# A change to a kernel

A Trainium2 kernel in Tile. Each change is traced through the code before it is run; then its result is given, and at the end why.

## The inputs

From the reference program:

~~~python
D_MODEL = 1024
BATCH = 1
SEQ = 1024
DEPTH = 1
N_HEADS = 8
N_KV_HEADS = 2
HEAD_DIM = 64
Q_WIDTH = N_HEADS * HEAD_DIM
KV_WIDTH = N_KV_HEADS * HEAD_DIM
ROPE_THETA = 500000.0
ROT_FRACTION = 4
IDX_HEADS = 8
IDX_DIM = 64
IDXQ_WIDTH = IDX_HEADS * IDX_DIM
TOPK_MAX = 256
Q_BLOCK = 128
CONV_DIM = 512
CONV_WIDTH = 3
N_BRANCHES = 2
IN_SPLIT_SIZES = (Q_WIDTH, KV_WIDTH, KV_WIDTH, IDXQ_WIDTH, IDX_DIM, IDX_HEADS,
                  CONV_DIM, CONV_DIM, CONV_DIM, N_BRANCHES * D_MODEL)
IN_WIDTH = Q_WIDTH + 2 * KV_WIDTH + IDXQ_WIDTH + IDX_DIM + IDX_HEADS + 3 * CONV_DIM + N_BRANCHES * D_MODEL
N_GROUPS = 4
EXPERTS_PER_GROUP = 8
N_EXPERTS = N_GROUPS * EXPERTS_PER_GROUP
EXPERT_TOPK = 2
D_EXPERT = 512
EXPERT_BLOCK = 128
LN_EPS = 1e-5
DEEPNORM_ALPHA = (2 * DEPTH) ** 0.25
DEEPNORM_BETA = (8 * DEPTH) ** -0.25
kernel_name = "hybrid_dsa_shortconv_hmoe_block"
_drawn_inputs = setup_inputs
def setup_inputs(seed: int = 0) -> dict:
    key = jax.random.key(seed)
    ks = jax.random.split(key, 20)
    nrm = jax.random.normal
    L = DEPTH
    v_lo = Q_WIDTH + KV_WIDTH
    v_hi = v_lo + KV_WIDTH
    w_in = nrm(ks[1], (L, D_MODEL, IN_WIDTH), jnp.float32) * D_MODEL ** -0.5
    w_in = w_in.at[:, :, v_lo:v_hi].multiply(DEEPNORM_BETA)
    return {
        "x": nrm(ks[0], (BATCH, SEQ, D_MODEL), jnp.float32),
        "w_in": w_in,
        "gate_bias": 0.01 * nrm(ks[2], (L, N_BRANCHES * D_MODEL), jnp.float32),
        "w_attn_up": nrm(ks[3], (L, Q_WIDTH, D_MODEL), jnp.float32) * Q_WIDTH ** -0.5 * DEEPNORM_BETA,
        "w_conv_up": nrm(ks[4], (L, CONV_DIM, D_MODEL), jnp.float32) * CONV_DIM ** -0.5 * DEEPNORM_BETA,
        "conv_w": nrm(ks[5], (L, CONV_WIDTH, CONV_DIM), jnp.float32) * CONV_WIDTH ** -0.5,
        "w_out": nrm(ks[6], (L, D_MODEL, D_MODEL), jnp.float32) * D_MODEL ** -0.5 * DEEPNORM_BETA,
        "ln1_g": 1.0 + 0.02 * nrm(ks[7], (L, D_MODEL), jnp.float32),
        "ln1_b": 0.02 * nrm(ks[8], (L, D_MODEL), jnp.float32),
        "router_group_w": nrm(ks[9], (L, D_MODEL, N_GROUPS), jnp.float32) * D_MODEL ** -0.5,
        "router_group_b": 0.01 * nrm(ks[10], (L, N_GROUPS), jnp.float32),
        "router_expert_w": nrm(ks[11], (L, N_GROUPS, D_MODEL, EXPERTS_PER_GROUP), jnp.float32) * D_MODEL ** -0.5,
        "router_expert_b": 0.01 * nrm(ks[12], (L, N_GROUPS, EXPERTS_PER_GROUP), jnp.float32),
        "w_gate_e": nrm(ks[13], (L, N_EXPERTS, D_MODEL, D_EXPERT), jnp.float32) * D_MODEL ** -0.5,
        "w_up_e": nrm(ks[14], (L, N_EXPERTS, D_MODEL, D_EXPERT), jnp.float32) * D_MODEL ** -0.5,
        "w_down_e": nrm(ks[15], (L, N_EXPERTS, D_EXPERT, D_MODEL), jnp.float32) * D_EXPERT ** -0.5 * DEEPNORM_BETA,
        "ln2_g": 1.0 + 0.02 * nrm(ks[16], (L, D_MODEL), jnp.float32),
        "ln2_b": 0.02 * nrm(ks[17], (L, D_MODEL), jnp.float32),
    }
def setup_inputs(seed=0):
    import zlib
    import numpy as np
    out = dict(_drawn_inputs(seed))
    spreads = {}
    factors = {'gate_bias': 41.528,
     'w_attn_up': 3.267,
     'router_group_b': 8.0,
     'router_expert_b': 21.19,
     'ln2_g': 8.152,
     'ln2_b': 8.206}
    for name, (base, spread) in spreads.items():
        noise = np.random.default_rng([zlib.crc32(name.encode()), seed]).standard_normal(out[name].shape)
        drawn = base * np.exp(spread * noise) if base else spread * noise
        out[name] = __import__('jax').numpy.asarray(drawn.astype(out[name].dtype))
    for name, factor in factors.items():
        out[name] = (out[name] * factor).astype(out[name].dtype)
    return out
~~~

## The kernel

This version passes the check below. Parts that the changes do not touch are left out, as marked.

~~~python
import math
from contextlib import ExitStack, contextmanager
import numpy as np
import concourse.bass as bass
import concourse.tile as tile
from concourse import mybir
F32 = mybir.dt.float32
F32R = mybir.dt.float32r
I16 = mybir.dt.int16
U16 = mybir.dt.uint16
I32 = mybir.dt.int32
AF = mybir.ActivationFunctionType
OP = mybir.AluOpType
AX = mybir.AxisListType
P = 128
S = 1024
D = 1024
KT = D // P
NB = S // P
NH = 8
HD = 64
NE = 32
DE = 512
TOPK = 256
LN_EPS = 1e-5
ALPHA = 2.0 ** 0.25
NEG = -1.0e30
NOVF = 15
QUOTA = {"w": 5, "c": 8, "a": 3, "g": 3}
LATE = 20000
AHEAD = 2
BATCH = 6
SPARE = (5, 6, 11, 16, 21, 26)
SPAGES = 8
PREFETCH = 6
FINE = 10
ORDER = (2, 3, 6, 7, 0, 1, 4, 5)
EARLY_OUT = 5
OUT_STEP = 2
SIG = 2
ATH = 1
OHB = 8
LO0 = 2
ATAG = "c"
OUT_AT = 3
NT = 3
LAST = 4
DVE_NORM = (7,)
POOL_NORM = ()
FAST = ()
FINISH = {8: (5, 7), 9: (6,), 10: ()}
YTAG = {29: "aa", 30: "ac", 31: "cw"}
MINFILL = 400.
MINFILL0 = 800.
FILLEND = 32
ET = mybir.EngineType
class PageList:
    def __init__(self, pages):
        self.pages = pages
    def __getitem__(self, key):
        return self.pages[key[1] // 2][:, key[1] % 2]
def build(tc, I, out):
    nc = tc.nc
    es = ExitStack()
    PSUM = bass.MemoryType.PSUM
    const = es.enter_context(tc.tile_pool(name="const", bufs=1))
    dram = es.enter_context(tc.tile_pool(name="dram", bufs=1, space=bass.MemoryType.DRAM))
    ot_d = dram.tile([P, 4, S], F32, name="ot_d")
    qn_d = dram.tile([S, 512], F32, name="qn_d")
    ga_d = dram.tile([8, P, S], F32, name="ga_d")
    gc_d = dram.tile([8, P, S], F32, name="gc_d")
    h1_d = dram.tile([S, D], F32, name="h1_d")
    y_d = dram.tile([S, D], F32, name="y_d")
    def iota(shape, pattern, base, mult, name, pool=None):
        t = (pool or const).tile(shape, F32, name=name)
        nc.gpsimd.iota(t, pattern=pattern, base=base, channel_multiplier=mult,
                       allow_small_or_imprecise_dtypes=True)
        return t
    diff = iota([P, P], [[1, P]], 0, -1, "diff")
    ident = const.tile([P, P], F32, name="ident")
    nc.vector.tensor_scalar(ident, diff, 0.0, None, op0=OP.is_equal)
    identr = const.tile([P, P], F32R, name="identr")
    nc.vector.tensor_copy(identr, ident)
    bias01 = const.tile([P, 2 * P], F32, name="bias01")
    nc.vector.memset(bias01, 0.0)
    nc.vector.tensor_scalar(bias01[:, P:], diff, 0.0, NEG, op0=OP.is_gt, op1=OP.mult)
    wis = const.tile([P, NB, 8], F32, name="wis")
    big = es.enter_context(tc.tile_pool(name="big", bufs=4))
    pg = es.enter_context(tc.tile_pool(name="pg", bufs=1))
    def page(name, shape=(P, 1024), dt=F32, tag="w"):
        return pg.tile(list(shape), dt, name=name, tag=tag, bufs=QUOTA[tag])
    def prio(offset):
        @contextmanager
        def g():
            tc.cur_priority += offset
            yield
            tc.cur_priority -= offset
        return g()
    def chunk(name, shape, dt=F32R):
        return big.tile(list(shape), dt, name=name, tag="er")
    def part(name, shape, tag, bufs, dt=F32, pool=None):
        return (pool or kv).tile(list(shape), dt, name=name, tag=tag, bufs=bufs)
    exps = {}
    def split(src, hi, lo, hi_eng="act", lo_eng="dve"):
        if hi_eng == "act":
            exps["last"] = nc.scalar.activation(hi, src, AF.Copy).ins
        else:
            nc.vector.tensor_copy(hi, src)
        eng = nc.vector if lo_eng == "dve" else nc.gpsimd
        eng.tensor_tensor(lo, src, hi.bitcast(F32), op=OP.subtract)
    def load_split(src, r, h, l, lo_eng="dve"):
        nc.sync.dma_start(r, src)
        split(r, h, l, lo_eng=lo_eng)
    def mm3(ps, sh, sl, mh, ml, start, stop):
        nc.tensor.matmul(ps, sh, mh, start=start, stop=False)
        nc.tensor.matmul(ps, sh, ml, start=False, stop=False)
        return nc.tensor.matmul(ps, sl, mh, start=False, stop=stop).ins
    dp = ExitStack()
    ps = dp.enter_context(tc.tile_pool(name="ps", bufs=2, space=PSUM))
    def psf(name, shape=(P, 512), tag="f", dt=F32):
        return ps.tile(list(shape), dt, name=name, tag=tag, bufs={"f": 2, "l": 3, "tr": 2, "pv": 1}[tag])
    d0 = ExitStack()
    kv = d0.enter_context(tc.tile_pool(name="kv", bufs=1))
    def load_pair(name, i, cols, tag, w, rtag="w"):
        r = page("wr", [P, 2, cols], tag=rtag)
        h = page("wh", [P, 2, cols], F32R, tag)
        l = page("wl", [P, 2, cols], F32R, tag)
        load_split(I[name][:, 2 * i:2 * i + 2], r, h, l)
        w[0].extend((h[:, 0], h[:, 1]))
        w[1].extend((l[:, 0], l[:, 1]))
# ... lines 131 to 143 left out
    cosb = const.tile([P, NB, 16], F32, name="cosb")
    nc.sync.dma_start(cosb, I["rope"][0])
    sinb = const.tile([P, NB, 16], F32, name="sinb")
    nc.sync.dma_start(sinb, I["rope"][1])
    gbias = const.tile([P, 16], F32, name="gbias")
    nc.sync.dma_start(gbias, I["gate_bias"])
    cw = const.tile([P, 4, 3], F32, name="cw")
    nc.sync.dma_start(cw, I["conv_w"])
    kT = kv.tile([P, 3, S], F32R, name="kT")
    kiT = [page("kiT", dt=F32R, tag="g") for _ in range(2)]
    vhl = kv.tile([P, NB, 2, P], F32R, name="vhl")
    def load_nat(name, cols, tags):
        w = [], []
        for i in range(4):
            load_pair(name, i, cols, tags[i], w, "wg"[i % 2])
        return w
    def proj_nat(w, cols, t):
        p = psf("pj")
        for k in range(KT):
            mm3(p[:, :cols], xh[k][:, t * P:(t + 1) * P], xl[k][:, t * P:(t + 1) * P], w[0][k], w[1][k],
                k == 0, k == KT - 1)
        return p
    def rope(n, t, heads):
        c = cosb[:, t, :][:, None, :].to_broadcast([P, heads, 16])
        s0 = sinb[:, t, 0:8][:, None, :].to_broadcast([P, heads, 8])
        s1 = sinb[:, t, 8:16][:, None, :].to_broadcast([P, heads, 8])
        a = kv.tile([P, 8, 16], F32, name="ropea", tag="ropea", bufs=1)
        b = kv.tile([P, 8, 16], F32, name="ropeb", tag="ropeb", bufs=1)
        a, b = a[:, :heads], b[:, :heads]
        nc.gpsimd.tensor_tensor(b[:, :, 0:8], n[:, :, 8:16], s0, op=OP.mult)
        nc.gpsimd.tensor_tensor(b[:, :, 8:16], n[:, :, 0:8], s1, op=OP.mult)
        nc.gpsimd.tensor_tensor(a, n[:, :, 0:16], c, op=OP.mult)
        nc.gpsimd.tensor_tensor(n[:, :, 0:16], a, b, op=OP.add)
    def stack(n, flip=0):
        st = page("st", [P, NH, 2, HD], F32R, "a")
        n3 = n.rearrange("p (h d) -> p h d", h=NH)
        for a, h0, h1 in ((0, 0, NH - flip), (1, NH - flip, NH)):
            if h1 > h0:
                nc.vector.tensor_copy(st[:, h0:h1, a], n3[:, h0:h1])
                nc.gpsimd.tensor_tensor(st[:, h0:h1, 1 - a], n3[:, h0:h1], st[:, h0:h1, a].bitcast(F32),
                                        op=OP.subtract)
        return st
    def stack_T(st, qT, half):
        tr = psf("tr", (P, 4, P), "tr", F32R)
        for h in range(4):
            nc.tensor.transpose(tr[:, h], st[:, 4 * half + h].rearrange("p a d -> p (a d)"), identr)
        nc.scalar.activation(qT[:, 4 * half:4 * half + 4], tr, AF.Copy)
# ... lines 191 to 204 left out
        st = page("kst", [P, 5, P], F32R, "a")
# ... lines 206 to 212 left out
        tr = psf("tr", (P, 4, P), "tr", F32R)
# ... lines 214 to 217 left out
        tr = psf("tr", (P, 4, P), "tr", F32R)
# ... lines 219 to 222 left out
    for t in range(2, NB):
# ... lines 224 to 227 left out
        st = stack(qn)
        qT = page("qiT", [P, NH, P], F32R, "a")
        for half in range(2):
            stack_T(st, qT, half)
        L = (t + 1) * P
        sc = kv.tile([P, L], F32, name=f"score{t}")
# ... lines 234 to 255 left out
    junk = kv.tile([P, S], U16, name="junk")
    keys = kv.tile([P, 18 * P], U16, name="keys")
    def topk(blocks):
        ng = len(blocks)
        V = nc.vector
        def tmp(name, dt=F32):
            return const.tile([P, ng], dt, name=f"{name}{blocks[0]}")
        cnt, acc, neg, sg, off, need = [tmp(n) for n in ("cnt", "acc", "neg", "sg", "off", "need")]
        hi, lo, msk = [tmp(n, I32) for n in ("thi", "tlo", "msk")]
        L = [(t + 1) * P for t in blocks]
        key = [keys[:, sum(L[:i]):sum(L[:i + 1])] for i in range(ng)]
        def count(op, dt, c, o):
            for i in range(ng):
                V.tensor_scalar(junk[:, :L[i]], key[i].bitcast(dt), c[:, i:i + 1], None, op0=op, op1=OP.add,
                                accum_out=o[:, i:i + 1])
        def descend(name, base, dt, above=None):
            c = tmp(name)
            V.memset(c, base + 32768.0)
            for bit in range(15, -1, -1):
                count(OP.is_ge, dt, c, cnt)
                if above is not None:
                    V.tensor_tensor(cnt, cnt, above, op=OP.add)
                step = float(1 << bit)
                V.tensor_scalar(acc, cnt, TOPK - 0.5, step, op0=OP.is_ge, op1=OP.mult)
                V.scalar_tensor_tensor(c, acc, -step / 2 if bit else -1.0, c, op0=OP.add, op1=OP.add)
            return c
# ... lines 282 to 287 left out
        above = tmp("above")
        count(OP.is_gt, I16, th, above)
        V.tensor_scalar(neg, th, 0.0, None, op0=OP.is_lt)
        V.tensor_scalar(sg, neg, -2.0, 1.0, op0=OP.mult, op1=OP.add)
        V.tensor_scalar(off, neg, 65535.0, None, op0=OP.mult)
# ... lines 293 to 299 left out
        V.tensor_scalar(msk, neg, 32767.0, None, op0=OP.mult)
        V.tensor_tensor(hi, hi, msk, op=OP.bitwise_xor)
        V.tensor_scalar(hi, hi, 16, None, op0=OP.logical_shift_left)
        V.tensor_tensor(tl, tl, sg, op=OP.mult)
        V.tensor_tensor(lo, tl, off, op=OP.add)
        V.tensor_tensor(hi, hi, lo, op=OP.bitwise_or)
        for i, t in enumerate(blocks):
            s = score[t]
            T = hi.bitcast(F32)[:, i:i + 1]
# ... lines 309 to 316 left out
    def load_col(j, rtag="a"):
        r = page("cr", [P, KT, P], tag=rtag)
        h = page("ch", [P, KT, P], F32R)
        l = page("cl", [P, KT, P], F32R)
        load_split(I["w_ct"][j], r, h, l, "pool")
        return h, l
    def proj_col(j, use):
        h, l = load_col(j)
        for n in range(2):
            c = slice(n * 512, n * 512 + 512)
            p = psf("pc")
            for k in range(KT):
                mm3(p, h[:, k], l[:, k], xh[k][:, c], xl[k][:, c], k == 0, k == KT - 1)
            use(p, c)
    def load_up(name, j, late=False):
        w = page("uw", [P, 2, 4, P], F32R)
        r = page("ur", [P, 4, P], tag="a") if late else part("ur", [P, 4, P], "u", 2)
        load_split(I[name][j], r, w[:, 0], w[:, 1], "pool")
        return w
    convh, convl = [], []
    conv_y = {}
    def conv_in(i):
        cc = page("cc", tag="g")
        proj_col(3 * i, lambda p, c: nc.scalar.activation(cc[:, c], p, AF.Copy))
        proj_col(3 * i + 1, lambda p, c: nc.vector.tensor_tensor(cc[:, c], p, cc[:, c], op=OP.mult))
        y = page("y", tag="g")
        nc.vector.tensor_scalar(y, cc, cw[:, i, 2:3], None, op0=OP.mult)
        nc.vector.scalar_tensor_tensor(y[:, 1:], cc[:, :S - 1], cw[:, i, 1:2], y[:, 1:], op0=OP.mult, op1=OP.add)
        nc.vector.scalar_tensor_tensor(y[:, 2:], cc[:, :S - 2], cw[:, i, 0:1], y[:, 2:], op0=OP.mult, op1=OP.add)
        conv_y[i] = y
    def conv_out(i):
        y = conv_y[i]
        h = page("convh", dt=F32R, tag="c")
        l = page("convl", dt=F32R, tag="c")
        def gated(p, c):
            nc.vector.tensor_tensor(y[:, c], p, y[:, c], op=OP.mult)
            split(y[:, c], h[:, c], l[:, c], lo_eng="pool")
        proj_col(3 * i + 2, gated)
        convh.append(h)
        convl.append(l)
    def up_half(uw, xh, xl, n, p):
        for k in range(4):
            yield mm3(p, uw[:, 0, k], uw[:, 1, k], xh(k), xl(k), k == 0, k == 3)
    def gconv_tile(j):
        uw = load_up("w_cu", j)
        g = page("g", tag="g")
        proj_col(12 + j, lambda p, c: nc.scalar.activation(g[:, c], p, AF.Sigmoid, bias=gbias[:, 8 + j:9 + j],
                                                           scale=1.0))
        for n in range(2):
            c = slice(n * 512, n * 512 + 512)
            p = psf("pu")
            for _ in up_half(uw, lambda k: convh[k][:, c], lambda k: convl[k][:, c], n, p):
                pass
            nc.vector.tensor_tensor(g[:, c], p, g[:, c], op=OP.mult)
        nc.sync.dma_start(gc_d[j], g)
# ... lines 372 to 386 left out
    def load_att(i, c, h, l, tag):
        load_split(ot_d[:, 2 * i:2 * i + 2, c], page("ar", [P, 2, 512], tag=tag)[:, :, :c.stop - c.start], h, l)
    def merge(n):
        for _ in range(2):
            mt.append(chunk("mt", [P, 8, 2, 256]))
        ah, al = att[n]
        c = slice(n * 512, n * 512 + 512)
        for j in range(8):
            uw = load_up("w_au", j, n == 1)
            gg = page("gg", [P, 2, 512], tag="g")
            nc.sync.dma_start(gg[:, 0], ga_d[j][:, c])
            ggs.append(nc.sync.dma_start(gg[:, 1], gc_d[j][:, c]).ins)
            p = psf("pu")
            for k, m in enumerate(up_half(uw, lambda k: ah[:, k], lambda k: al[:, k], n, p)):
                if k == SIG:
                    with tc.issue_after(exps["ph"]), tc.issue_after(exps["exp"]):
                        nc.scalar.activation(gg[:, 0], gg[:, 0], AF.Sigmoid, bias=gbias[:, j:j + 1], scale=1.0)
                if k == 3:
                    nc.vector.tensor_tensor(gg[:, 0], p, gg[:, 0], op=OP.mult)
                    nc.vector.tensor_tensor(gg[:, 1], gg[:, 0], gg[:, 1], op=OP.add)
                    for q in range(2):
                        split(gg[:, 1, q * 256:(q + 1) * 256], mt[2 * n + q][:, j, 0], mt[2 * n + q][:, j, 1])
                yield
# ... lines 410 to 417 left out
    def att_query(b):
        qn = part("aqn", [P, 512], "ah", 2)
        nc.sync.dma_start(qn, qn_d[b * P:(b + 1) * P, :])
        st = stack(qn, 4)
        qTs[b] = page("qT", [P, NH, P], F32R, "a")
        for half in range(2):
            yield 512
            stack_T(st, qTs[b], half)
    probs = {}
    def att_probs(b, hp):
        L = (b + 1) * P
# ... lines 429 to 462 left out
        def products(k0, n):
            ph, pl = halves[k0]
            for i, w in enumerate((ph, pl)):
                for kk in range(n):
                    k = k0 + kk
                    nc.tensor.matmul(o, vhl[:, k, g], w[:, kk].rearrange("p a q -> p (a q)"), start=k + i == 0,
                                     stop=k == b and i == 1)
# ... lines 470 to 502 left out
    for i in range(FILLEND):
        const_w = MINFILL if i >= 8 else MINFILL0
        if i < len(units):
            L = (units[i][0] + 1) * P
# ... lines 507 to 513 left out
    for _ in att_query(0):
        pass
    for i in range(len(units) + AHEAD):
# ... lines 517 to 527 left out
        while gens:
            for gn in list(gens):
                cost = next(gn, None)
                if cost is None:
                    gens.remove(gn)
                    continue
                if done == 1 and i >= len(units):
                    fill = merge(0)
                    done = 2
                if done == 2:
                    next(fill, None)
                    continue
                credit += ratio * (cost + (MINFILL if i >= 8 else MINFILL0))
                while credit > 0:
                    credit -= 1536
                    if next(fill, 0) == 0 and done == 0:
                        done = 1
                        a = chunk("att0", [P, 2, 4, 512])
# ... lines 546 to 549 left out
    ath = [page("ath", [P, 2, 512], F32R, "c") for _ in range(4)]
    with tc.issue_after(exps["ph"]):
        for i in range(2):
            split(ar[i][:, :, :384], ath[i][:, :, :384], ath[2 + i][:, :, :384])
# ... lines 554 to 556 left out
    for _ in fill:
        pass
    d0.close()
    ovr = es.enter_context(tc.tile_pool(name="ovr", bufs=1, side="right"))
    sp = es.enter_context(tc.tile_pool(name="sp", bufs=SPAGES, side="right"))
    dr = ExitStack()
    rt = dr.enter_context(tc.tile_pool(name="rt", bufs=1, side="right"))
    wr = rt.tile([P, KT, 36], F32, name="wr")
    nc.sync.dma_start(wr, I["w_router"])
    rb = rt.tile([P, 36], F32, name="rb")
    nc.sync.dma_start(rb, I["b_router"].to_broadcast([P, 36]))
    lgt = rt.tile([P, NB, 36], F32, name="lgt")
    ones = rt.tile([P, P], F32, name="ones")
    nc.vector.memset(ones, 1.0)
    woh, wol = {}, {}
    def spage(name, dt=F32):
        return sp.tile([P, 1024], dt, name=name, tag="p")
    def load_out(i):
        if i in (2, 3, 6, 7):
            h, l = spage("woh", F32R), spage("wol", F32R)
        else:
            h = page("woh", dt=F32R, tag="w" if i in (4, 5) else "c")
            l = page("wol", dt=F32R, tag="w" if i in (4, 5) else "c")
        load_split(I["w_out"][:, i], page("wor", tag="c"), h, l)
        woh[i], wol[i] = h, l
    def norm_params(pool, i):
        g = pool("lng")
        nc.sync.dma_start(g, I["ln"][2 * i:2 * i + 1].to_broadcast([P, D]))
        b = pool("lnb")
        nc.sync.dma_start(b, I["ln"][2 * i + 1:2 * i + 2].to_broadcast([P, D]))
        return g, b
    def layer_norm(s, st, g, b, o, sq):
        nc.vector.tensor_scalar(st[:, 1:2], st[:, 0:1], -1.0 / D, None, op0=OP.mult)
        nc.scalar.activation(sq, s, AF.Square, bias=st[:, 1:2], scale=1.0, accum_out=st[:, 2:3])
        nc.vector.tensor_scalar(st[:, 3:4], st[:, 2:3], 1.0 / D, LN_EPS, op0=OP.mult, op1=OP.add)
        nc.scalar.activation(st[:, 4:5], st[:, 3:4], AF.Sqrt)
        nc.vector.reciprocal(st[:, 5:6], st[:, 4:5])
        nc.vector.scalar_tensor_tensor(o, s, st[:, 1:2], g, op0=OP.add, op1=OP.mult)
        for c in (slice(0, D // 2), slice(D // 2, D)):
            nc.vector.scalar_tensor_tensor(o[:, c], o[:, c], st[:, 5:6], b[:, c], op0=OP.mult, op1=OP.add)
    for i, _ in enumerate(merge(1)):
        if i % 4 == OUT_STEP and 0 <= i // 4 - OUT_AT < EARLY_OUT:
            with tc.issue_after(ggs[-1]):
                load_out(ORDER[i // 4 - OUT_AT])
    for i in ORDER[EARLY_OUT:]:
        load_out(i)
    g1, b1 = norm_params(lambda n: page(n, tag="c"), 0)
    raw0 = [page("er", tag=t) for t in "wcc"] + [rt.tile([P, 1024], F32, name="er")]
    for j, r in enumerate(raw0):
        nc.sync.dma_start(r, I["w_e"][0][:, 1024 * j:1024 * (j + 1)])
    iota32 = iota([P, NE], [[1, NE]], 0, 0, "iota32")
    iota128 = iota([P, P], [[1, P]], 0, 0, "iota128")
    tokm = iota([P, NB], [[P, NB]], -2 * S, 1, "tokm")
    pcol = iota([P, 1], [[0, 1]], 0, 1, "pcol")
    upper = rt.tile([P, P], F32, name="upper")
    nc.vector.tensor_scalar(upper, diff, 0.0, None, op0=OP.is_gt)
    V = nc.vector
    gates = const.tile([P, 2, NB], F32, name="gates")
    M = [ovr.tile([P, NB, NE], F32, name=f"M{k}") for k in range(2)]
    R = [rt.tile([P, NB, 2, NE], F32, name=f"R{k}") for k in range(2)]
    msum = rt.tile([P, NB, NE], F32, name="msum")
    mpre = rt.tile([P, NB + 1, NE], F32, name="mpre")
    pos = ovr.tile([P, 2, NB], F32, name="pos")
    V.memset(mpre[:, 0], 0.0)
    early = rt.tile([P, 2 * NE], F32, name="early")
    def choose(b0, b1, inline):
        n = b1 - b0
        bs = slice(b0, b1)
        def small(name, shape):
            return rt.tile([P] + list(shape), F32, name=f"{name}{b0}")
        def first_max(vals, m, name):
            mxv = small(name + "m", [n])
            V.tensor_reduce(mxv, vals, axis=AX.X, op=OP.max)
            eq = small(name + "q", [n, m])
            V.tensor_tensor(eq, vals, mxv[:, :, None].to_broadcast([P, n, m]), op=OP.is_equal)
            V.scalar_tensor_tensor(eq, eq, -64.0, iota32[:, :m][:, None, :].to_broadcast([P, n, m]), op0=OP.mult,
                                   op1=OP.add)
            ix = small(name + "i", [n])
            V.tensor_reduce(ix, eq, axis=AX.X, op=OP.min)
            return mxv, ix
        def onehot(o, ix, m, base):
            V.scalar_tensor_tensor(o, ix[:, :, None].to_broadcast([P, n, m]), base,
                                   iota32[:, :m][:, None, :].to_broadcast([P, n, m]), op0=OP.add, op1=OP.is_equal)
            return o
# ... lines 641 to 651 left out
        v1, i1 = first_max(sel, 8, "r1")
        def odds():
            ge = small("ge", [n, 4])
            V.tensor_tensor(ge, gl, gmax[:, :, None].to_broadcast([P, n, 4]), op=OP.subtract)
            V.tensor_tensor(v1, v1, v0, op=OP.subtract)
            nc.scalar.activation(ge, ge, AF.Exp)
            nc.scalar.activation(v1, v1, AF.Exp)
            return ge
        if inline:
            ge = odds()
        for k, ix in enumerate((i0, i1)):
            V.scalar_tensor_tensor(ix, grp, 8.0, ix, op0=OP.mult, op1=OP.add)
            onehot(M[k][:, bs], ix, NE, 64.0 * 9)
        V.tensor_tensor(msum[:, bs], M[0][:, bs], M[1][:, bs], op=OP.add)
        w = n * NE
        for t in range(b0, b1):
            V.tensor_tensor(mpre[:, t + 1], mpre[:, t], msum[:, t], op=OP.add)
        def weights(ge):
            pgrp = small("pgrp", [n])
            V.tensor_reduce(pgrp, ge, axis=AX.X, op=OP.add)
            V.tensor_scalar(v0, v1, 1.0, None, op0=OP.add)
            V.tensor_tensor(v0, v0, pgrp, op=OP.mult)
            V.reciprocal(gates[:, 0, bs], v0)
            V.tensor_tensor(gates[:, 1, bs], gates[:, 0, bs], v1, op=OP.mult)
            for k in range(2):
                nc.gpsimd.tensor_tensor(R[k][:, bs, 1], M[k][:, bs],
                                        gates[:, k, bs][:, :, None].to_broadcast([P, n, NE]), op=OP.mult)
        def places():
            pp = psf("pj")
            nc.tensor.matmul(pp[:, :w], upper, msum[:, bs].rearrange("p t e -> p (t e)"), start=True, stop=False)
            nc.tensor.matmul(pp[:, :w], ones, mpre[:, bs].rearrange("p t e -> p (t e)"), start=False, stop=True)
            for k in range(2):
                nc.gpsimd.tensor_tensor(R[k][:, bs, 0], M[k][:, bs],
                                        tokm[:, bs][:, :, None].to_broadcast([P, n, NE]), op=OP.mult)
            if inline:
                weights(ge)
            tmp = small("tmp", [2, n, NE])
            for k in range(2):
                V.tensor_tensor(tmp[:, k], M[k][:, bs], pp[:, :w].rearrange("p (t e) -> p t e", t=n), op=OP.mult)
            V.tensor_reduce(pos[:, :, bs], tmp, axis=AX.X, op=OP.add)
            ohs = {}
            for t in range(b0, b1):
                for k in range(2):
                    ohs[t, k] = rt.tile([P, P], F32, name="oh", tag="oh", bufs=OHB)
                    V.tensor_scalar(ohs[t, k], iota128, pos[:, k, t:t + 1], None, op0=OP.is_equal)
            return ohs
        def collect(p, ohs):
            for i, (t, k) in enumerate(ohs):
                nc.tensor.matmul(p[:, 0:2 * NE], ohs[t, k], R[k][:, t].rearrange("p a e -> p (a e)"),
                                 start=i == 0, stop=i == len(ohs) - 1)
        return places, odds, weights, collect
    xns, h1s, mixed = {}, {}, {}
    def mix_step(t, n, k):
        cs, c = slice(t % 2 * P, t % 2 * P + P), slice(n * 512, n * 512 + 512)
        mm3(mixed[t, n], mt[t // 2][:, k, 0, cs], mt[t // 2][:, k, 1, cs], woh[k][:, c], wol[k][:, c],
            k == ORDER[0], k == ORDER[-1])
    def mix(t, between):
        xn = xns[t] = page("xn", tag="g")
        nc.sync.dma_start(xn, I["x"][t * P:(t + 1) * P, :])
        st = part("lnst", [P, 8], "lnst", 2, pool=pg)
        if t == 0:
            for n in range(2):
                for u in range(2):
                    mixed[u, n] = psf("mix", tag="f" if u and n else "l")
            for k in ORDER:
                for u in range(2):
                    for n in range(2):
                        mix_step(u, n, k)
        for n in range(2):
            c = slice(n * 512, n * 512 + 512)
            if t > 1:
                mixed[t, n] = psf("mix", tag="l")
                for k in ORDER:
                    mix_step(t, n, k)
            V.scalar_tensor_tensor(xn[:, c], xn[:, c], ALPHA, mixed.pop((t, n)), op0=OP.mult, op1=OP.add,
                                   accum_out=st[:, 6 + n:7 + n])
            if n == 0:
                between()
        V.tensor_tensor(st[:, 0:1], st[:, 6:7], st[:, 7:8], op=OP.add)
        h1 = h1s[t] = page("h1", tag="a")
        layer_norm(xn, st, g1, b1, h1, h1)
        nc.sync.dma_start(h1_d[t * P:(t + 1) * P, :], h1)
    hTs = {}
    def turn(t):
        h1, xn = h1s.pop(t), xns.pop(t)
        nc.scalar.activation(xn, h1, AF.Copy, scale=ALPHA)
        nc.sync.dma_start(y_d[t * P:(t + 1) * P, :], xn)
        hT = hTs[t] = page("h1T", [P, KT, P], tag="a")
        for half in range(2):
            tr = psf("tr", (P, 4, P), "tr")
            for k in range(4):
                kk = 4 * half + k
                nc.tensor.transpose(tr[:, k], h1[:, kk * P:(kk + 1) * P], ident)
            exps["turn"] = nc.scalar.activation(hT[:, 4 * half:4 * half + 4], tr, AF.Copy).ins
    def logits(t):
        hT = hTs.pop(t)
        p = psf("pj")
        for k in range(KT):
            nc.tensor.matmul(p[:, :36], hT[:, k], wr[:, k], start=k == 0, stop=k == KT - 1)
        V.tensor_tensor(lgt[:, t], p[:, :36], rb, op=OP.add)
    gidx = const.tile([P, NE], I32, name="gidx")
    gate = const.tile([P, NE], F32, name="gate")
    for t in range(NB):
        mix(t, lambda: turn(max(0, t - 1 - (t == 2))) if t > 1 else None)
        for u in range(0 if t == 2 else t - 1, t) if t > 1 else ():
            if u == 1 and t == 2:
                turn(1)
            logits(u)
        if t == BATCH:
            places, odds, weights, collect = choose(0, BATCH, False)
    ohs = places()
    weights(odds())
    turn(NB - 1)
    logits(NB - 1)
    pe = psf("pe", tag="pv")
    collect(pe, ohs)
    V.tensor_scalar(early[:, 0:NE], pe[:, 0:NE], 2.0 * S, None, op0=OP.add)
    V.tensor_copy(early[:, NE:2 * NE], pe[:, NE:2 * NE])
    tensor_order.close()
    d2 = ExitStack()
    def mpage(name, shape=(P, 1024), dt=F32, tag="m", bufs=5):
        return mg.tile(list(shape), dt, name=name, tag=tag, bufs=bufs)
    xg = {}
    def token_rows(i):
        xg[i] = page("xg", tag="a")
        nc.gpsimd.memset(xg[i], 0.0)
    raw, parts, xT, gu, act, hT = {}, {}, {}, {}, {}, {}
    def w_load(i, e, c, load):
        if i in SPARE:
            raw[e, c] = [spage("er") for _ in range(4)]
            for j, r in enumerate(raw[e, c]):
                load(r, c, j)
        else:
            r = big.tile([P, 4, 1024], F32, name="er", tag="er")
            raw[e, c] = [r[:, j] for j in range(4)]
            if i < len(chunks) - FINE:
                load(r, c)
            else:
                for j in range(4):
                    load(r[:, j], c, j)
    lo_tags = []
    def lo_page(j):
        if not lo_tags:
            lo_tags.extend("wwwgwwgg")
        return page("el", dt=F32R, tag=lo_tags.pop(0))
    def split_hi(e, c):
        parts[e, c] = [page("eh", dt=F32R, tag="c") for _ in range(4)], []
        for j, h in enumerate(parts[e, c][0]):
            nc.scalar.activation(h, raw[e, c][j], AF.Copy)
    def split_lo(e, c, engines):
        hi, lo = parts[e, c]
        r = raw[e, c]
        for eng in engines:
            j = len(lo)
            lo.append(lo_page(j))
            eng.tensor_tensor(lo[j], r[j], hi[j].bitcast(F32), op=OP.subtract)
        if len(lo) == 4:
            raw.pop((e, c))
    def w_split(e, c, pool=True):
        r = raw.pop((e, c))
        hi, lo = parts[e, c] = [], []
        for j in range(4):
            hi.append(page("eh", dt=F32R, tag="c"))
            lo.append(lo_page(j))
            split(r[j], hi[j], lo[j], lo_eng="pool" if pool and j == 3 else "dve")
    def gather(e, gi):
        nc.gpsimd.indirect_dma_start(out=xg[e % 3], out_offset=None, in_=h1_d,
                                     in_offset=bass.IndirectOffsetOnAxis(ap=gi, axis=0),
                                     bounds_check=S - 1, oob_is_err=False)
    def tokens_T(e):
        xT[e] = [mpage(n, [P, KT, P], F32R, "m", 5) for n in ("exh", "exl")]
        for half in range(2):
            tr = ps2.tile([P, 4, P], F32, name="etr", tag="etr")
            for k in range(4):
                kk = 4 * half + k
                nc.tensor.transpose(tr[:, k], xg[e % 3][:, kk * P:(kk + 1) * P], ident)
            split(tr, xT[e][0][:, 4 * half:4 * half + 4], xT[e][1][:, 4 * half:4 * half + 4])
    def gate_up(e, c, half):
        if half == 0:
            gu[e, c] = ps2.tile([P, DE], F32, name=f"gu{c}", tag=f"gu{c}")
        hi, lo = parts[e, c]
        for k in range(4 * half, 4 * half + 4):
            cs = slice((k % 2) * DE, (k % 2 + 1) * DE)
            mm3(gu[e, c], xT[e][0][:, k], xT[e][1][:, k], hi[k // 2][:, cs], lo[k // 2][:, cs], k == 0, k == KT - 1)
        if half == 0:
            return
        p = gu.pop((e, c))
# ... lines 839 to 841 left out
        V.tensor_tensor(act[e], p, act[e], op=OP.mult)
    def hidden_T(e):
        hT[e] = mpage("hT", [P, 2, 4, P], F32R, "m", 5)
        tr = ps2.tile([P, 4, P], F32, name="etr", tag="etr")
        for k in range(4):
            nc.tensor.transpose(tr[:, k], act[e][:, k * P:(k + 1) * P], ident)
        split(tr, hT[e][:, 0], hT[e][:, 1])
    def down(e, gt, between=None):
        py = ps2.tile([P, D], F32, name="py", tag="py", bufs=1)
        hi, lo = parts[e, 2]
        for k in range(4):
            for n in range(2):
                cs = slice(n * 512, n * 512 + 512)
                mm3(py[:, cs], hT[e][:, 0, k], hT[e][:, 1, k], hi[k][:, cs], lo[k][:, cs], k == 0, k == 3)
            if k == 1 and between is not None:
                between()
        yo = spage("yo")
        if e == NE - 1:
            keep(e, py, gt)
        nc.scalar.activation(yo, py, AF.Copy, scale=gt)
        return yo
    def scatter(yo, si):
        nc.gpsimd.indirect_dma_start(out=y_d, out_offset=bass.IndirectOffsetOnAxis(ap=si, axis=0),
                                     in_=yo, in_offset=None, bounds_check=S - 1, oob_is_err=False, compute_op=OP.add)
    late = {}
    def keep(e, yo, gt=None):
        oh = spage("loh", F32R)
        yh, yl = (page("yh", [P, 2, 512], F32R, t) for t in YTAG[e])
        V.tensor_scalar(oh, iota_s, gidxf[:, e:e + 1], None, op0=OP.is_equal)
        for n in range(2):
            c = slice(n * 512, n * 512 + 512)
            if gt is None:
                split(yo[:, c], yh[:, n], yl[:, n])
            else:
                nc.scalar.activation(yh[:, n], yo[:, c], AF.Copy, scale=gt)
                V.scalar_tensor_tensor(yl[:, n], yo[:, c], gt, yh[:, n].bitcast(F32), op0=OP.mult, op1=OP.subtract)
        late[e] = oh, yh, yl
    def load_expert(e):
        def load(r, c, j=None):
            w = I["w_e"][e][:, 4096 * c:4096 * (c + 1)].rearrange("p (j n) -> p j n", j=4)
            nc.sync.dma_start(r, w if j is None else w[:, j])
        return load
    chunks = [(0, 0)]
    for e in range(NE - 1):
        chunks += [(e, 1), (e + 1, 0), (e, 2)]
    chunks[-1:] = [(NE - 1, 1), (NE - 2, 2), (NE - 1, 2)]
    def next_load(i):
        if i < len(chunks):
            w_load(i, *chunks[i], load_expert(chunks[i][0]))
    raw[chunks[0]] = raw0
    for i in range(1, PREFETCH):
        next_load(i)
    with tc.manual_schedule(engines={ET.PE, ET.DVE, ET.Activation, ET.Pool}):
        with tc.issue_after(exps["turn"]):
            split_hi(*chunks[0])
            split_hi(*chunks[1])
        G = nc.gpsimd
        split_lo(*chunks[0], [V, V, G, G])
        token_rows(0)
        token_rows(1)
        places, odds, weights, collect = choose(BATCH, NB, True)
        ohs = places()
        pi = psf("pi", tag="l")
        collect(pi, ohs)
        split_lo(*chunks[1], [V, G])
        V.tensor_tensor(gidx, pi[:, 0:NE], early[:, 0:NE], op=OP.add)
        V.tensor_tensor(gate, pi[:, NE:2 * NE], early[:, NE:2 * NE], op=OP.add)
        token_rows(2)
        for e in range(3):
            gather(e, gidx[:, e:e + 1])
        pc = psf("pj")
        nc.tensor.matmul(pc[:, :NE], ones, mpre[:, NB], start=True, stop=True)
        cnts = ovr.tile([P, NE], F32, name="cnts")
        V.tensor_copy(cnts, pc[:, :NE])
        dr.close()
        mg = d2.enter_context(tc.tile_pool(name="mg", bufs=1, side="right"))
        ovp = d2.enter_context(tc.tile_pool(name="ovp", bufs=1, side="right"))
        dp.close()
        ps2 = d2.enter_context(tc.tile_pool(name="ps2", bufs=2, space=PSUM))
        split_lo(*chunks[1], [V, V])
        tokens_T(0)
    tensor_order = ExitStack()
    tensor_order.enter_context(tc.manual_schedule(engines={ET.PE}))
    if True:
        for i, (e, c) in enumerate(chunks):
            next_load(i + PREFETCH)
            if i + 2 < len(chunks):
                w_split(*chunks[i + 2], i + 2 < len(chunks) - LAST)
            if c == 2:
                yo = down(e, gate[:, e:e + 1], (lambda: hidden_T(NE - 1)) if e == NE - 2 else None)
                if e < NE - NT:
                    scatter(yo, gidx[:, e:e + 1])
                else:
                    if e < NE - 1:
                        keep(e, yo)
                    late[e] += yo,
                continue
            gate_up(e, c, 0)
            if c == 0 and e > 0:
                hidden_T(e - 1)
            if c == 1:
                if e == NE - NT - 1:
                    iota_s = spage("iota_s")
                    nc.gpsimd.iota(iota_s, pattern=[[1, S]], base=0, channel_multiplier=0,
                                   allow_small_or_imprecise_dtypes=True)
                    gidxf = const.tile([P, NE], F32, name="gidxf")
# ... lines 948 to 954 left out
    warm = const.tile([P, 1], F32, name="warm")
    def second_norm(rows):
        yr = [big.tile([P, 4, 1024], F32, name="yr", tag="er") for _ in range(2)]
        ys = [yr[t // 4][:, t % 4] for t in range(NB)]
        sts = [mg.tile([P, 8], F32, name="lnst", tag="lnst", bufs=NB) for t in range(NB)]
        ps_, done = {}, {}
        for t, y in enumerate(ys):
            nc.sync.dma_start(y, y_d[t * P:(t + 1) * P, :])
        def products(t, lo, hi):
            for n in range(2):
                if lo == 0:
                    ps_[t, n] = ps2.tile([P, DE], F32, name=f"gu{n}", tag=f"gu{n}")
                for i in range(lo, hi):
                    oh, yh, yl, _ = rows[i]
                    for w in (yh, yl):
                        nc.tensor.matmul(ps_[t, n], oh[:, t * P:(t + 1) * P], w[:, n], start=i == 0 and w is yh,
                                         stop=i == len(rows) - 1 and w is yl)
        def add(t, n):
            y, c = ys[t], slice(n * 512, n * 512 + 512)
            V.scalar_tensor_tensor(y[:, c], ps_[t, n], 1.0, y[:, c], op0=OP.mult, op1=OP.add,
                                   accum_out=sts[t][:, 6 + n:7 + n])
        def square(t):
            y, st, sq = ys[t], sts[t], page("sq", tag="c")
            if rows:
                V.tensor_scalar(st[:, 1:2], st[:, 6:7], st[:, 7:8], -1.0 / D, op0=OP.add, op1=OP.mult)
            else:
                nc.scalar.activation(sq, y, AF.Copy, accum_out=st[:, 0:1])
                V.tensor_scalar(st[:, 1:2], st[:, 0:1], -1.0 / D, None, op0=OP.mult)
            nc.scalar.activation(sq, y, AF.Square, bias=st[:, 1:2], scale=1.0, accum_out=st[:, 2:3])
        def root(t):
            st = sts[t]
            V.tensor_scalar(st[:, 3:4], st[:, 2:3], 1.0 / D, LN_EPS, op0=OP.mult, op1=OP.add)
            nc.scalar.activation(st[:, 4:5], st[:, 3:4], AF.Sqrt)
        def scale(t):
            y, st = ys[t], sts[t]
            V.reciprocal(st[:, 5:6], st[:, 4:5])
            if t not in DVE_NORM:
                V.tensor_tensor(st[:, 1:2], st[:, 1:2], st[:, 5:6], op=OP.mult)
                nc.scalar.activation(y, y, AF.Identity, bias=st[:, 1:2], scale=st[:, 5:6])
                if t not in FAST:
                    nc.gpsimd.tensor_tensor(y, y, g2, op=OP.mult)
                if t in POOL_NORM:
                    nc.gpsimd.tensor_tensor(y, y, b2, op=OP.add)
        def finish(t):
            y, st = ys[t], sts[t]
            if t in DVE_NORM:
                V.scalar_tensor_tensor(y, y, st[:, 1:2], g2, op0=OP.add, op1=OP.mult)
                V.scalar_tensor_tensor(y, y, st[:, 5:6], b2, op0=OP.mult, op1=OP.add)
            elif t not in POOL_NORM:
                if t in FAST:
                    V.tensor_tensor(y, y, g2, op=OP.mult)
                V.tensor_tensor(y, y, b2, op=OP.add)
            nc.sync.dma_start(out[t * P:(t + 1) * P, :], y)
# ... lines 1008 to 1028 left out
    nbx = ovr.tile([P, NE], F32, name="nbx")
    nbi = ovr.tile([P, NE], I32, name="nbi")
    V.tensor_scalar(nbi, cnts, 127.0, None, op0=OP.add)
    V.tensor_scalar(nbi, nbi, 7, None, op0=OP.arith_shift_right)
    V.tensor_scalar(nbx, nbi, -1.0, 0.0, op0=OP.add, op1=OP.max)
    oend = const.tile([P, NE], F32, name="oend")
    V.tensor_tensor_scan(oend, nbx, nbx, 0.0, op0=OP.add, op1=OP.bypass)
    obase = ovr.tile([P, NE], F32, name="obase")
    V.tensor_tensor(obase, oend, nbx, op=OP.subtract)
    ovs = const.tile([P, 2, NB], F32, name="ovs")
    ovm = ovr.tile([P, 2, NB], F32, name="ovm")
    for k in range(2):
        tmp = ovr.tile([P, NB, NE], F32, name="tmpo", tag="tmpo")
        V.tensor_tensor(tmp, M[k], obase[:, None, :].to_broadcast([P, NB, NE]), op=OP.mult)
        V.tensor_reduce(ovs[:, k], tmp, axis=AX.X, op=OP.add)
    V.scalar_tensor_tensor(ovs, ovs, 128.0, pos, op0=OP.mult, op1=OP.add)
    V.tensor_scalar(ovm, pos, 128.0, None, op0=OP.is_ge)
    V.scalar_tensor_tensor(ovs, ovs, -127.0, ovm, op0=OP.add, op1=OP.mult)
    V.tensor_scalar(ovs, ovs, -1.0, None, op0=OP.add)
    nov = const.tile([P, 1], I32, name="nov")
    V.tensor_copy(nov, oend[:, NE - 1:NE])
    it = const.tile([P, 1], F32, name="it")
    V.memset(it, 0.0)
    dg = const.tile([P, 2, NB, 2], F32, name="dg")
# ... lines 1053 to 1057 left out
    with tc.For_i(0, n_over, 1):
        ov = ovp.tile([P, 2 * NB], F32, name="ov", tag="ov")
        sc_ = ovp.tile([P, 4], F32, name="osc", tag="osc")
        V.tensor_scalar(sc_[:, 0:1], it, -128.0, None, op0=OP.mult)
        V.tensor_scalar(ov, ovs.rearrange("p k t -> p (k t)"), sc_[:, 0:1], None, op0=OP.add)
        po = ps2.tile([P, DE], F32, name="gu0", tag="gu0")
        for i in range(2 * NB):
            oh = ovp.tile([P, P], F32, name="oh2", tag="oh2", bufs=2)
# ... lines 1066 to 1068 left out
        oi = ovp.tile([P, 8], I32, name="oi", tag="oi")
        og = ovp.tile([P, 4], F32, name="og", tag="og")
        V.tensor_scalar(oi[:, 0:1], po[:, 0:1], 2.0 * S, None, op0=OP.add)
        V.tensor_copy(og[:, 0:1], po[:, 1:2])
        em = ovp.tile([P, NE], F32, name="em", tag="em")
        V.tensor_scalar(em, oend, it, None, op0=OP.is_le, op1=OP.add, accum_out=sc_[:, 1:2])
# ... lines 1075 to 1077 left out
        def load(r, c):
            nc.gpsimd.indirect_dma_start(out=r.rearrange("p j n -> p (j n)"), out_offset=None, in_=w_rows,
                                         in_offset=bass.IndirectOffsetOnAxis(ap=oi[:, 1 + c:2 + c], axis=0),
                                         bounds_check=NE * P * 3 - 1, oob_is_err=False)
# ... lines 1082 to 1098 left out
        V.tensor_scalar(it, it, 1.0, None, op0=OP.add)
# ... lines 1100 to 1105 left out
    def tiled(m):
        return c(m.reshape(-1, P, m.shape[1]).transpose(1, 0, 2))
# ... lines 1108 to 1130 left out
    ge = a["w_gate_e"][0].reshape(NE, KT, P, DE).transpose(0, 2, 1, 3).reshape(NE, P, -1)
# ... lines 1132 to 1134 left out
    half = 8
# ... lines 1136 to 1141 left out
def kernel(**inputs):
    import concourse.bacc as _bacc
    from concourse.bass_utils import run_bass_kernel_spmd as _run
    arrays = pack(inputs)
    nc = _bacc.Bacc("TRN2", target_bir_lowering=False, num_devices=1)
    I = {n: nc.dram_tensor(f"in_{n}", a.shape, mybir.dt.from_np(a.dtype), kind="ExternalInput").ap()
         for n, a in arrays.items()}
    out = nc.dram_tensor("out_h", (S, D), F32, kind="ExternalOutput").ap()
    with tile.TileContext(nc, schedule_with_timeline_sim=True) as tc:
        build(tc, I, out)
    r = _run(nc, [{f"in_{n}": a for n, a in arrays.items()}], core_ids=[0])
    return r.results[0]["out_h"].reshape(1, S, D)
~~~

## The check

Each version is built for the chip and then run in the instruction-level simulator with its race detector on. The run must end, and the outputs must be finite and agree with the reference within bounds. A version can fail by a data race, a semaphore race, a deadlock, NaN or inf, wrong values, a read of memory that it has not written, or a refusal by the build. The simulator fills memory that was never written with NaN and refuses most reads of bytes that still belong to an earlier tile. Tile gives a tile its slot at its first write; tiles of one tag take their slots in the order in which the code first writes them, while other ready work may be reordered; a deadlock over slots is found when the kernel is built.

## Change 1, to the kernel above

~~~diff
--- before.py
+++ after.py
@@ -30,16 +30,16 @@
 LATE = 20000
 AHEAD = 2
 BATCH = 6
-SPARE = (5, 6, 11, 16, 21, 26)
+SPARE = (4, 5, 10, 15, 20, 25)
 SPAGES = 8
-PREFETCH = 6
+PREFETCH = 5
 FINE = 10
 ORDER = (2, 3, 6, 7, 0, 1, 4, 5)
 EARLY_OUT = 5
 OUT_STEP = 2
 SIG = 2
 ATH = 1
-OHB = 8
+MEMS = 0
 LO0 = 2
 ATAG = "c"
 OUT_AT = 3
@@ -588,12 +588,13 @@
     def layer_norm(s, st, g, b, o, sq):
         nc.vector.tensor_scalar(st[:, 1:2], st[:, 0:1], -1.0 / D, None, op0=OP.mult)
         nc.scalar.activation(sq, s, AF.Square, bias=st[:, 1:2], scale=1.0, accum_out=st[:, 2:3])
+        nc.vector.scalar_tensor_tensor(o, s, st[:, 1:2], g, op0=OP.add, op1=OP.mult)
         nc.vector.tensor_scalar(st[:, 3:4], st[:, 2:3], 1.0 / D, LN_EPS, op0=OP.mult, op1=OP.add)
-        nc.scalar.activation(st[:, 4:5], st[:, 3:4], AF.Sqrt)
+        exps["sqrt"] = nc.scalar.activation(st[:, 4:5], st[:, 3:4], AF.Sqrt).ins
         nc.vector.reciprocal(st[:, 5:6], st[:, 4:5])
-        nc.vector.scalar_tensor_tensor(o, s, st[:, 1:2], g, op0=OP.add, op1=OP.mult)
         for c in (slice(0, D // 2), slice(D // 2, D)):
-            nc.vector.scalar_tensor_tensor(o[:, c], o[:, c], st[:, 5:6], b[:, c], op0=OP.mult, op1=OP.add)
+            exps["h1"] = nc.vector.scalar_tensor_tensor(o[:, c], o[:, c], st[:, 5:6], b[:, c], op0=OP.mult,
+                                                        op1=OP.add).ins
     for i, _ in enumerate(merge(1)):
         if i % 4 == OUT_STEP and 0 <= i // 4 - OUT_AT < EARLY_OUT:
             with tc.issue_after(ggs[-1]):
@@ -601,9 +602,6 @@
     for i in ORDER[EARLY_OUT:]:
         load_out(i)
     g1, b1 = norm_params(lambda n: page(n, tag="c"), 0)
-    raw0 = [page("er", tag=t) for t in "wcc"] + [rt.tile([P, 1024], F32, name="er")]
-    for j, r in enumerate(raw0):
-        nc.sync.dma_start(r, I["w_e"][0][:, 1024 * j:1024 * (j + 1)])
     iota32 = iota([P, NE], [[1, NE]], 0, 0, "iota32")
     iota128 = iota([P, P], [[1, P]], 0, 0, "iota128")
     tokm = iota([P, NB], [[P, NB]], -2 * S, 1, "tokm")
@@ -692,7 +690,7 @@
             ohs = {}
             for t in range(b0, b1):
                 for k in range(2):
-                    ohs[t, k] = rt.tile([P, P], F32, name="oh", tag="oh", bufs=OHB)
+                    ohs[t, k] = rt.tile([P, P], F32, name="oh", tag="oh", bufs=12)
                     V.tensor_scalar(ohs[t, k], iota128, pos[:, k, t:t + 1], None, op0=OP.is_equal)
             return ohs
         def collect(p, ohs):
@@ -729,20 +727,24 @@
                 between()
         V.tensor_tensor(st[:, 0:1], st[:, 6:7], st[:, 7:8], op=OP.add)
         h1 = h1s[t] = page("h1", tag="a")
-        layer_norm(xn, st, g1, b1, h1, h1)
+        layer_norm(xn, st, g1, b1, h1, page("sq", tag="c"))
         nc.sync.dma_start(h1_d[t * P:(t + 1) * P, :], h1)
     hTs = {}
     def turn(t):
         h1, xn = h1s.pop(t), xns.pop(t)
-        nc.scalar.activation(xn, h1, AF.Copy, scale=ALPHA)
-        nc.sync.dma_start(y_d[t * P:(t + 1) * P, :], xn)
         hT = hTs[t] = page("h1T", [P, KT, P], tag="a")
         for half in range(2):
             tr = psf("tr", (P, 4, P), "tr")
             for k in range(4):
                 kk = 4 * half + k
                 nc.tensor.transpose(tr[:, k], h1[:, kk * P:(kk + 1) * P], ident)
-            exps["turn"] = nc.scalar.activation(hT[:, 4 * half:4 * half + 4], tr, AF.Copy).ins
+            if half and t == NB - 1:
+                V.tensor_copy(hT[:, 4:8], tr)
+            else:
+                exps["turn"] = nc.scalar.activation(hT[:, 4 * half:4 * half + 4], tr, AF.Copy).ins
+        with tc.issue_after(exps["turn"]):
+            nc.scalar.activation(xn, h1, AF.Copy, scale=ALPHA)
+        nc.sync.dma_start(y_d[t * P:(t + 1) * P, :], xn)
     def logits(t):
         hT = hTs.pop(t)
         p = psf("pj")
@@ -760,7 +762,9 @@
         if t == BATCH:
             places, odds, weights, collect = choose(0, BATCH, False)
     ohs = places()
-    weights(odds())
+    with tc.issue_after(exps["sqrt"]):
+        ge = odds()
+    weights(ge)
     turn(NB - 1)
     logits(NB - 1)
     pe = psf("pe", tag="pv")
@@ -794,10 +798,12 @@
         if not lo_tags:
             lo_tags.extend("wwwgwwgg")
         return page("el", dt=F32R, tag=lo_tags.pop(0))
-    def split_hi(e, c):
-        parts[e, c] = [page("eh", dt=F32R, tag="c") for _ in range(4)], []
-        for j, h in enumerate(parts[e, c][0]):
-            nc.scalar.activation(h, raw[e, c][j], AF.Copy)
+    def split_hi(e, c, j0, j1):
+        if j0 == 0:
+            parts[e, c] = [], []
+        for j in range(j0, j1):
+            parts[e, c][0].append(page("eh", dt=F32R, tag="c"))
+            nc.scalar.activation(parts[e, c][0][j], raw[e, c][j], AF.Copy)
     def split_lo(e, c, engines):
         hi, lo = parts[e, c]
         r = raw[e, c]
@@ -888,26 +894,28 @@
     def next_load(i):
         if i < len(chunks):
             w_load(i, *chunks[i], load_expert(chunks[i][0]))
-    raw[chunks[0]] = raw0
-    for i in range(1, PREFETCH):
+    for i in range(PREFETCH):
         next_load(i)
     with tc.manual_schedule(engines={ET.PE, ET.DVE, ET.Activation, ET.Pool}):
+        G = nc.gpsimd
+        L0 = [V, V, G, G]
+        with tc.issue_after(exps["sqrt"]):
+            split_hi(*chunks[0], 0, 2)
         with tc.issue_after(exps["turn"]):
-            split_hi(*chunks[0])
-            split_hi(*chunks[1])
-        G = nc.gpsimd
-        split_lo(*chunks[0], [V, V, G, G])
-        token_rows(0)
-        token_rows(1)
+            split_hi(*chunks[0], 2, 4)
+        for i in range(MEMS):
+            token_rows(i)
+        with tc.issue_after(exps["h1"]):
+            split_lo(*chunks[0], L0)
         places, odds, weights, collect = choose(BATCH, NB, True)
         ohs = places()
         pi = psf("pi", tag="l")
         collect(pi, ohs)
-        split_lo(*chunks[1], [V, G])
         V.tensor_tensor(gidx, pi[:, 0:NE], early[:, 0:NE], op=OP.add)
         V.tensor_tensor(gate, pi[:, NE:2 * NE], early[:, NE:2 * NE], op=OP.add)
-        token_rows(2)
         for e in range(3):
+            if e >= MEMS:
+                token_rows(e)
             gather(e, gidx[:, e:e + 1])
         pc = psf("pj")
         nc.tensor.matmul(pc[:, :NE], ones, mpre[:, NB], start=True, stop=True)
@@ -918,7 +926,7 @@
         ovp = d2.enter_context(tc.tile_pool(name="ovp", bufs=1, side="right"))
         dp.close()
         ps2 = d2.enter_context(tc.tile_pool(name="ps2", bufs=2, space=PSUM))
-        split_lo(*chunks[1], [V, V])
+        w_split(*chunks[1])
         tokens_T(0)
     tensor_order = ExitStack()
     tensor_order.enter_context(tc.manual_schedule(engines={ET.PE}))
~~~

### Trace

1. The diff, hunk by hunk.
 - Constants: `SPARE` becomes (4, 5, 10, 15, 20, 25), `PREFETCH` 5, `MEMS = 0`, and `OHB` goes.
 - `layer_norm`: the first write of `o` moves ahead of the variance work, and `exps["sqrt"]` and `exps["h1"]` are recorded.
 - `raw0` goes: pages of tags w, c, c and one 4 KiB `rt` tile.
 - `oh` gets 12 slots.
 - `mix`: the square goes to a page "sq" of tag "c".
 - `turn`: the scaled copy moves behind the transposes. For t = 7 the second half is evacuated by the Vector engine.
 - `odds()` is placed after the last Sqrt.
 - `split_hi` takes a range.
 - Prologue: chunk 0 comes through `w_load`. Chunk 1 is split by `w_split` after `dp.close()`. The memsets of `xg` sit beside their gathers.

2. Names. Is every new key set before it is read? `exps["sqrt"]` and `exps["h1"]` are set in `layer_norm`, called by `mix(0)` to `mix(7)`, all traced before `ge = odds()`. `exps["turn"]` for t = 7 is set at half 0. Half 1 takes the Vector branch and leaves it alone, so the `issue_after` that follows names a ScalarE instruction already traced. The new outer `ge` is a local of `build`. Inside `choose`, `ge` is its own local through `if inline: ge = odds()`, and the closure `places` reads that one. `raw0`, `OHB` and the old `split_hi` signature have no use left in the printed lines.

3. `layer_norm`, values. Square reads `s` and the negated mean and writes `sq`. Then `o = (s + st1) * g`, and both halves become `o * st5 + b`. `st[:, 5:6]` is written by `reciprocal` before the halves are traced. Formerly `sq` and `o` were one tile and Square was overwritten. Now they are separate, and `o` gets its first bytes from a full-width write. The arithmetic is the same.

4. Tag "c", 8 slots. Does the extra "sq" page fit? Weights held through the mixing: `load_out` puts i = 0 and 1 in "c", h and l each, so 4 pages. g1 and b1 make 6. The `wor` pages die after their split. Formerly `raw0` took the last two slots. Now sq_0 and sq_1 take those, and sq_2 can take sq_0's slot, since nothing reads a "sq" page beyond its own write. After sq_7 come eh0 to eh3 of chunk 0, then four of chunk 1. By the last Sqrt the products of `mix(7)` are finished, so the 4 weight pages are free. g1 and b1 go with the last norm. The eight eh pages need exactly 8, none of which waits on a later instruction.

5. Tag "w", 5 slots. woh/wol for i = 4 and 5 take 4. The fifth, once `raw0[0]`, is empty. Lo pages draw from "wwwgwwgg": chunk 0 takes w, w, w, g and chunk 1 w, w, g, g. That is 5 of w and 3 of g, the quotas exactly. Chunk 2 then waits for `gate_up(0, 0)`, which waits only for chunk 0's parts and `tokens_T(0)`. The g slots come from xn_5, xn_6 and xn_7. xn_7 is freed by its store to `y_d`, which depends on its delayed copy, and that on turn(7)'s half 0. Neither depends on chunk 1.

6. h1_2 can take s0 once turn(0)'s transposes and scaled copy and mix(0)'s store to `h1_d` are done. The copy now waits for turn(0)'s hT copy, and hT_0 already has s2. Next `logits(0)` frees s2 and hT_1 takes it. In `mix(3)` turn(2) runs: hT_2 takes s1 and h1_3 follows on a freed slot. At the end, h1_7 is the last row block and turn(7) makes hT_7, with h1_6 gone. xg 0, 1, 2 come after hT_7. The memset of xg 0 is now behind Pool's products in `choose`, which need logits(7), and those of xg 1 and 2 are behind gather 0, which reads `gidx`, so hT_7's reader is upstream. No loop forms.

7. Tag "er" of `big`, 4 slots. mt holds four at first. Chunks 0 to 3 take them as mt[0] to mt[3] are done with, and mt[3] ends with `mix(7)`. Chunk 4 is in `SPARE`. In the loop, i = 0 loads 5 (spare) and i = 1 loads 6 into chunk 0's slot, split in the prologue. i = 6 loads 11 into chunk 6's, split at i = 4. i = 25 loads 30 into chunk 26's, split at i = 24. i = 26 loads 31 into chunk 27's, split at i = 25. Each release is earlier in code than its load.

8. Spare pages, 8. The four woh/wol pairs fill them. Chunk 4 takes 4 before the loop and chunk 5 takes 4 at i = 0. `yo` of expert 0 at i = 3 needs a page of chunk 4, split at i = 2. Chunk 10 at i = 5 finds chunk 5 split at i = 3. Chunks 15, 20 and 25 load at i = 10, 15 and 20 with the previous spare chunk split two iterations earlier. This holds.

9. Does chunk 0 carry the same bytes as `raw0`? `load_expert(0)` takes `[:, 0:4096]` viewed as "p (j n)" with j = 4, so piece j is columns 1024j onward. `raw[e, c]` lists `r[:, j]`. Equal. `split_lo` pops the entry at the fourth lo, and `w_split(*chunks[1])` pops (0, 1), which nothing popped before.

10. Space and one-hots. `rt` loses a 4 KiB tile and gains 4 tiles of 512 B, so it shrinks by 2 KiB. `choose(0, 6)` makes exactly 12 "oh" tiles. The later 4 wait for `collect(pe, ohs)`, traced earlier.

11. Engine rules. `V.tensor_copy(hT[:, 4:8], tr)` reads fp32 PSUM and writes fp32 SBUF, one PSUM input, with shape [P, 4, P] on both sides. The Trainium skill's PSUM page permits such a read by VectorE. The ScalarE read of half 0 uses another `tr` tile in its own bank. logits(7) reads both halves through tracked dependencies.

12. Edges in the manual block. ScalarE: eh0, eh1 after the Sqrt, then eh2, eh3 after turn(7), then `odds`, then chunk 1. Vector: lo0, lo1 after the last h1 piece, then `choose`. Could lo0 stall what it depends on? lo0 needs eh0, which needs chunk 0's load and a "c" slot. None of these needs a later Vector instruction. lo2 and lo3 on Pool need eh2 and eh3, which wait for turn(7)'s half-0 copy, fed by PE transposes of h1_7. `odds()` of the first batch waits for mix(7)'s Sqrt, while `weights` feeds `collect(pe)`, which PE reaches afterwards. No cycle.

13. Gathers. Pool runs memset xg0, gather 0, memset xg1, gather 1, and so on. Each gather reads `gidx`, written just before, and `h1_d`, whose eight stores are tracked. Rows out of bounds stay zero from the memset. `y_d` gets its ALPHA rows from the moved copy, and the scatters come later in code as accesses to the same DRAM tile.

14. Weighing. Parts of `choose` and the opening of `tensor_order` are left out, and nothing found leans on them. The riskiest new access is the "sq" page in a tag filled to its quota. It closes on the removed `raw0 = [page("er", tag=t) for t in "wcc"]`, which gives back two "c" slots. Next comes the later release of h1, closed by hT_t having its slot before the copy is needed. No race, unwritten read or slot cycle was met, so the forecast is a pass, with some doubt over slot order in unseen lines.

Verdict before the run: it passes the check (chance of passing: 85 in 100).

### Result

The version passed the check.

## Why change 1 passed

A near version deadlocked:

~~~text
DeadlockException: Deadlock detected!
Tile eh_7649 (needed by I-7650, InstActivation from kernel.py::803) is waiting for a slot of tag 'c' of pool 'pg' (bufs=8); all of that tag's slots are held by eh_7637, eh_7639, eh_7641, eh_7643, eh_7645, eh_7647, er_6759, er_6760.
Tile er_7907 (needed by I-7908, InstDMACopy from kernel.py::885) is waiting for a slot of tag 'er' (without tag= or offset=, a tile's tag is its name) of pool 'big' (bufs=4); all of that tag's slots are held by er_7621, er_7623, er_7625, er_7844.
If the tiles on a line above must be live at the same time, raise bufs= for their tag or give some of them another tag.
[cut]
~~~

From that version to this one (the hunks that bear on the fault; 7 others are left out):

~~~diff
--- before.py
+++ after.py
@@ -603,7 +603,4 @@
         load_out(i)
     g1, b1 = norm_params(lambda n: page(n, tag="c"), 0)
-    raw0 = [page("er", tag=t) for t in "wcc"] + [rt.tile([P, 1024], F32, name="er")]
-    for j, r in enumerate(raw0):
-        nc.sync.dma_start(r, I["w_e"][0][:, 1024 * j:1024 * (j + 1)])
     iota32 = iota([P, NE], [[1, NE]], 0, 0, "iota32")
     iota128 = iota([P, P], [[1, P]], 0, 0, "iota128")
@@ -892,27 +895,26 @@
         if i < len(chunks):
             w_load(i, *chunks[i], load_expert(chunks[i][0]))
-    raw[chunks[0]] = raw0
-    for i in range(1, PREFETCH):
+    for i in range(PREFETCH):
         next_load(i)
     with tc.manual_schedule(engines={ET.PE, ET.DVE, ET.Activation, ET.Pool}):
         G = nc.gpsimd
-        EA, EB, EC = [G] * 4, (0, [V, G]), [V, V]
+        L0 = [V, V, G, G]
         with tc.issue_after(exps["sqrt"]):
-            split_hi(*chunks[1], 0, H1)
+            split_hi(*chunks[0], 0, 2)
         with tc.issue_after(exps["turn"]):
-            split_hi(*chunks[1], H1, 4)
-            split_hi(*chunks[0], 0, 4)
-        split_lo(*chunks[1], EA)
-        token_rows(0)
-        token_rows(1)
+            split_hi(*chunks[0], 2, 4)
+        for i in range(MEMS):
+            token_rows(i)
+        with tc.issue_after(exps["h1"]):
+            split_lo(*chunks[0], L0)
         places, odds, weights, collect = choose(BATCH, NB, True)
         ohs = places()
         pi = psf("pi", tag="l")
         collect(pi, ohs)
-        split_lo(*chunks[EB[0]], EB[1])
         V.tensor_tensor(gidx, pi[:, 0:NE], early[:, 0:NE], op=OP.add)
         V.tensor_tensor(gate, pi[:, NE:2 * NE], early[:, NE:2 * NE], op=OP.add)
-        token_rows(2)
         for e in range(3):
+            if e >= MEMS:
+                token_rows(e)
             gather(e, gidx[:, e:e + 1])
         pc = psf("pj")
@@ -925,6 +927,5 @@
         dp.close()
         ps2 = d2.enter_context(tc.tile_pool(name="ps2", bufs=2, space=PSUM))
-        if EC:
-            split_lo(*chunks[0], EC)
+        w_split(*chunks[1])
         tokens_T(0)
     tensor_order = ExitStack()
~~~

Tag "c" of `pg` has 8 slots, and the prologue needs eight "eh" pages for chunks 0 and 1. This version deletes `raw0 = [page("er", tag=t) for t in "wcc"]`. Chunk 0 now lies in `big`, so no raw weight page shares "c" with the "eh" pages. The new "sq" pages are dead before that, because only their own norm uses them.

The near version kept `raw0` and split chunk 1 first. Its message shows six "eh" pages plus er_6759 and er_6760 in "c". By code order the six are chunk 1's four and chunk 0's first two, and eh_7649 is chunk 0's third. The two "er" pages are `raw0[1]` and `raw0[2]`, which cannot be released before chunk 0's second and third lo parts have read them; `raw0[2]` is also the source of the blocked split itself. The second lo part stood in `split_lo(*chunks[EB[0]], EB[1])` and the third in `split_lo(*chunks[0], EC)`, both behind `choose(BATCH, NB, True)`. Under `manual_schedule`, ScalarE sat at eh_7649 ahead of `odds()`'s Exp. The Vector and Pool engines needed that result before reaching the lo parts. That closes the cycle; the message prints only the slot holders, so the engine-order half comes from the code.

The kernel before the change also kept `raw0`, but it split chunk 0 first and ran `split_lo(*chunks[0], [V, V, G, G])` before `choose`.

On a chip. No chip run of this version is shown, and a pass in the simulator leaves that open.

The trace in hindsight. The forecast was right. Steps 4 and 14 decided it: four weight pages plus g1 and b1 make 6 of 8 "c" slots, and removing `raw0` returns two. The near version's message confirms that this was the tight spot. The counts of steps 5, 7, 8 and 10 (5 w and 3 g pages, chunk 30 on chunk 26's slot, spare chunks split two iterations earlier, 2 KiB less in `rt`) recount correctly. Steps 2 and 12 lean on `choose`, which is partly left out, although its `odds` and `places` are printed. Step 14's doubt over slot order in unseen lines is settled for the build. Step 12 did not name the ScalarE Exp in `choose` as the link that would turn a short "c" tag into a deadlock.

To carry over. When weight splits are reordered under a manual schedule, count the slots of each tag, including raw source pages that share it. Check that whatever releases those sources does not stand behind an instruction that needs the blocked engine.
